# A change to a kernel

A Trainium2 kernel in Tile for eight cores. Each change is traced through the code before it is run; then its result is given, and at the end why.

## The inputs

From the reference program:

~~~python
D_MODEL = 1024
BATCH = 1
SEQ = 2048
DEPTH = 1
CONV_CH = D_MODEL // 2
CONV_K = 31
CONV_GROUPS = 8
POOL_CH = D_MODEL // 2
POOL_WINDOWS = (2, 4, 8, 16)
N_POOL_GROUPS = len(POOL_WINDOWS)
POOL_GROUP_CH = POOL_CH // N_POOL_GROUPS
POOL_GROUP_OUT = D_MODEL // N_POOL_GROUPS
N_BRANCH = 2
COL_A_VAL = CONV_CH
COL_A_GATE = 2 * CONV_CH
COL_POOL = 2 * CONV_CH + POOL_CH
COL_GATE_A = COL_POOL + D_MODEL
IN_COLS = COL_POOL + N_BRANCH * D_MODEL
D_FF = ((8 * D_MODEL // 3 + 127) // 128) * 128
FFN_K = 3
ALPHA = (2.0 * DEPTH) ** 0.25
BETA = (8.0 * DEPTH) ** -0.25
LN_EPS = 1e-5
N_MOD = 6
kernel_name = "hybrid_conformer_pool_deepnorm_adaln_block"
_drawn_inputs = setup_float32
def setup_float32(seed: int = 0) -> dict:
    key = jax.random.key(0)
    ks = jax.random.split(key, 24)
    f32 = jnp.float32
    L = DEPTH
    def nrm(k, shape, scale):
        return jax.random.normal(k, shape, f32) * scale
    def gain(k, shape):
        return 1.0 + 0.05 * jax.random.normal(k, shape, f32)
    return {
        "x": jax.random.normal(ks[0], (BATCH, SEQ, D_MODEL), f32),
        "c": jax.random.normal(ks[1], (BATCH, D_MODEL), f32),
        "w_ada": nrm(ks[2], (L, D_MODEL, N_MOD * D_MODEL), 0.5 * D_MODEL ** -0.5),
        "b_ada": nrm(ks[3], (L, N_MOD * D_MODEL), 0.02),
        "w_in": nrm(ks[4], (L, D_MODEL, IN_COLS), D_MODEL ** -0.5),
        "w_dw_a": nrm(ks[5], (L, CONV_K, CONV_CH), CONV_K ** -0.5),
        "b_dw_a": nrm(ks[6], (L, CONV_CH), 0.02),
        "ln_a_g": gain(ks[7], (L, CONV_CH)),
        "ln_a_b": nrm(ks[8], (L, CONV_CH), 0.02),
        "w_pw_a": nrm(ks[9], (L, CONV_CH, D_MODEL), BETA * CONV_CH ** -0.5),
        "w_pool": nrm(ks[10], (L, N_POOL_GROUPS, POOL_GROUP_CH, POOL_GROUP_OUT), BETA * POOL_GROUP_CH ** -0.5),
        "pool_scale": gain(ks[11], (L, D_MODEL)),
        "w_out": nrm(ks[12], (L, D_MODEL, D_MODEL), BETA * D_MODEL ** -0.5),
        "ln1_g": gain(ks[13], (L, D_MODEL)),
        "ln1_b": nrm(ks[14], (L, D_MODEL), 0.02),
        "w_up": nrm(ks[15], (L, D_MODEL, 2 * D_FF), BETA * D_MODEL ** -0.5),
        "w_dw_f": nrm(ks[16], (L, FFN_K, 2 * D_FF), FFN_K ** -0.5),
        "b_dw_f": nrm(ks[17], (L, 2 * D_FF), 0.02),
        "w_down": nrm(ks[18], (L, D_FF, D_MODEL), BETA * D_FF ** -0.5),
        "ln2_g": gain(ks[19], (L, D_MODEL)),
        "ln2_b": nrm(ks[20], (L, D_MODEL), 0.02),
    }
def setup_float32(seed=0):
    import zlib
    import numpy as np
    out = dict(_drawn_inputs(seed))
    spreads = {}
    factors = {'b_ada': 8.0,
     'b_dw_a': 8.0,
     'ln_a_g': 33.883,
     'ln_a_b': 64.0,
     'pool_scale': 24.919,
     'ln1_b': 2.865,
     'b_dw_f': 28.287,
     'ln2_b': 2.95}
    for name, (base, spread) in spreads.items():
        noise = np.random.default_rng([zlib.crc32(name.encode()), seed]).standard_normal(out[name].shape)
        drawn = base * np.exp(spread * noise) if base else spread * noise
        out[name] = __import__('jax').numpy.asarray(drawn.astype(out[name].dtype))
    for name, factor in factors.items():
        out[name] = (out[name] * factor).astype(out[name].dtype)
    return out
def setup_inputs():
    return {k: jnp.asarray(v).astype(jnp.bfloat16) for k, v in setup_float32(0).items()}
~~~

## The kernel

This version passes the check below.

~~~python
import numpy as np
import ml_dtypes
from concourse.libnrt import ArmIdentity
from concourse.kernels.custom_comms.operand import get_peer_info
import concourse.bass as bass
import concourse.tile as tile
from concourse import mybir
BF = mybir.dt.bfloat16
F32 = mybir.dt.float32
AF = mybir.ActivationFunctionType
OP = mybir.AluOpType
ALPHA = 2.0 ** 0.25
EPS = 1e-5
NT = 256
HALO = 32
T = NT + HALO
NFF = 22
D = 1024
GROUPS = [list(range(8))]
BY_LOGICAL = {ArmIdentity(k, n=128).logical: ArmIdentity(k, n=128).pa for k in range(128)}
def input_shard_spec():
    return {"x": (None, ("core_a", "core_b", "hbm"), None)}
def consts():
    bf = ml_dtypes.bfloat16
    ident = np.eye(128, dtype=np.float32)
    i4 = np.zeros((128, 32), np.float32)
    for p in range(128):
        i4[p, p % 32] = 1
    esel = np.zeros((128, 32), np.float32)
    for s in range(4):
        for q in range(8):
            j = 30 - 4 * q - s
            if j >= 0:
                esel[j, s * 8 + q] = 0.5
    shared = np.concatenate([ident, i4, esel], axis=1).astype(bf)
    fid = np.zeros((128, 132), np.float32)
    for p in range(128):
        for m in range(128):
            fid[p, m] = p % 32 == m % 32
        fid[p, 128 + p // 32] = 1
    per = np.zeros((8, 128, 1 + 2 + 64), np.float32)
    for r in range(8):
        per[r, :, 0] = 0.0 if r == 0 else 1.0
        if r > 0:
            for j in range(2):
                per[r, 2 * (r - 1) + j, 1 + j] = 1.0
        for gi, w in enumerate((2, 4, 8, 16)):
            for t in range(16):
                per[r, :, 3 + gi * 16 + t] = w / min(t + 1, w) if r == 0 else 1.0
    return shared, per, fid
def kernel(tc, ins, outs):
    nc = tc.nc
    out = outs[0]
    shared_np, per_np, fid_np = consts()
    shared_d = nc.inline_tensor(shared_np, name="c_shared")
    per_d = nc.inline_tensor(per_np, name="c_per")
    fid_d = nc.inline_tensor(fid_np, name="c_fid")
    x = ins["x"]
    SYNC = mybir.DependencyInfo(mybir.DependencyClass.Sync, mybir.DependencyReason.DATA)
    def after(later, earlier):
        tc.add_manual_dep(later.ins, earlier.ins.name, SYNC, reason="queue depth")
    with tc.sbuf_pool(name="w", bufs=10) as wp, tc.sbuf_pool(name="k", bufs=1) as kp, \
            tc.sbuf_pool(name="d", bufs=2) as dp, tc.sbuf_pool(name="b", bufs=2) as bp, tc.sbuf_pool(name="e", bufs=3) as ep, \
            tc.tile_pool(name="dram", bufs=1, space=bass.MemoryType.DRAM) as hp, tc.psum_pool(name="ps", bufs=8) as pp, tc.manual_schedule():
        def bank(shape, dt=F32, name="bank"):
            return pp.tile(shape, dt, tag="bank", name=name)
        c_sb = kp.tile([128, 8], BF, name="c_sb")
        nc.scalar.dma_start(out=c_sb[:], in_=ins["c"][0, :].rearrange("(p j) -> p j", j=8))
        pid_act = nc.scalar.partition_id()
        wa1 = kp.tile([128, 8, 256], BF, name="wa1")
        nc.scalar.dma_start(out=wa1[:], in_=ins["w_ada"][0, :, bass.ds(pid_act * 256, 256)].rearrange("(p j) n -> p j n", j=8))
        nc.scalar.preload_act_table_set("gelu_apprx_tanh_and_others")
        xt = kp.tile([128, 2, D], BF, name="xt")
        for i in range(2):
            nc.sync.dma_start(out=xt[:, i, :], in_=x[0, 128 * i:128 * i + 128, :])
        csh = kp.tile([128, 192], BF, name="csh")
        nc.sync.dma_start(out=csh[:], in_=shared_d[:, :])
        wdw = kp.tile([31, 512], BF, name="wdw")
        nc.sync.dma_start(out=wdw[:], in_=ins["w_dw_a"][0])
        pid = nc.sync.partition_id()
        ba = kp.tile([128, 6], BF, name="ba")
        nc.sync.dma_start(out=ba[:, 0:2], in_=ins["b_ada"][0, bass.ds(pid * 256, 256)].rearrange("(p b) -> p b", b=2))
        nc.sync.dma_start(out=ba[:, 2:6], in_=ins["b_ada"][0, bass.ds(2048 + pid * 512, 512)].rearrange("(p b) -> p b", b=4))
        ident = csh[:, 0:128]
        i4 = csh[:, 128:160]
        esel = csh[:, 160:192]
        mhalf = kp.tile([128, 4], F32, name="mhalf")
        nc.vector.memset(mhalf[:], -0.5)
        ones_b = kp.tile([128, 1], BF, name="ones_b")
        nc.vector.memset(ones_b[:], 1.0)
        th_c = kp.tile([128, 8], F32, name="th_c")
        nc.scalar.activation(th_c[:], c_sb[:], AF.Tanh, scale=0.5)
        sc_f = kp.tile([128, 8], F32, name="sc_f")
        sc = kp.tile([128, 8], BF, name="sc")
        st = kp.tile([128, 2, 2, 6], F32, name="st")
        mv = kp.tile([128, 2, 2], F32, name="mv")
        rs = kp.tile([128, 4], F32, name="rs")
        ve = kp.tile([128, 4], F32, name="ve")
        xh = kp.tile([128, 2, D], BF, name="xh", tag="xh")
        def bn(i, h):
            nc.vector.bn_stats(st[:, i, h, :], xt[:, i, 512 * h:512 * h + 512])
        def aggr(i):
            nc.vector.bn_aggr(mv[:, i, :], st[:, i].rearrange("p h f -> p (h f)"))
        def veps(i):
            nc.vector.tensor_scalar(ve[:, i:i + 1], mv[:, i, 1:2], EPS, None, OP.add)
        def xpow(i):
            n = 128
            nc.gpsimd.tensor_tensor(rs[0:n, i:i + 1], ve[0:n, i:i + 1], mhalf[0:n, 0:1], OP.pow)
        def xnorm(i):
            n = 128
            nc.vector.tensor_scalar(xh[0:n, i, :], xt[0:n, i, :], mv[0:n, i, 0:1], rs[0:n, i:i + 1], OP.subtract, OP.mult)
        def matvec(wa, nb, boff, name):
            ps = bank([128, nb], name=f"ps_{name}")
            wv_ = wa.rearrange("p j (m b) -> p j b m", b=nb)
            for b in range(nb):
                for j in range(8):
                    nc.tensor.matmul(ps[:, b:b + 1], wv_[:, j, b, :], sc[:, j:j + 1], start=j == 0, stop=j == 7)
            mine = kp.tile([128, nb], F32, name=f"mine_{name}")
            last = nc.vector.tensor_tensor(mine[:], ps[:], ba[:, boff:boff + nb], OP.add)
            return mine, last
        def gather(nb, name, work):
            every = kp.tile([128, 8, nb], F32, name=f"every_{name}")
            with tc.collective(replica_groups=GROUPS, shared_outs=[every[:]], sems=1) as cc:
                mine, last = work()
                inc = cc.remote_dma_broadcast_einops(every[:], mine[:], remote_sem=cc.sems[0], repeat="R p f -> S p R f")
                cc.wait_inc(cc.sems[0], inc, acquire=[every[:]])
            return every[:].rearrange("p r b -> p (r b)"), last
        def warm(n, cols):
            ps = bank([128, 512], name="warm")
            for _ in range(n):
                nc.tensor.matmul(ps[:, 0:cols], xt[:, 1, 0:128], xt[:, 1, 0:cols], start=True, stop=True)
        def conv_weights():
            psw = bank([128, 16, 8], name="psw")
            for s in range(4):
                for g in range(16):
                    nc.tensor.matmul(psw[32 * s:32 * s + 32, g, :], wdw[:, 32 * g:32 * g + 32], esel[0:31, 8 * s:8 * s + 8],
                                     start=True, stop=True, tile_position=(0, 32 * s), skip_group_check=True)
            wv = kp.tile([128, 16, 8], BF, name="wv")
            nc.scalar.copy(wv[:], psw[:])
            return wv
        def conv_matrix(wv):
            wd_t = bp.tile([128, 4096], BF, tag="big", name="wd")
            wd = wd_t[:].rearrange("p (g q c) -> p g q c", g=16, q=8)
            nc.gpsimd.tensor_tensor(wd.rearrange("p g q c -> p (g q) c"),
                                    i4.unsqueeze(1).broadcast_to([128, 128, 32]),
                                    wv[:].rearrange("p g q -> p (g q)").unsqueeze(2).broadcast_to([128, 128, 32]), OP.mult)
            return wd
        xv = xh[:].rearrange("p i (r c b) -> p i r b c", r=4, b=2)
        pxs = {}
        for ks in ((0, 1), (2, 3), (4, 5), (6,), (7,)):
            ps = bank([128, len(ks), NT], BF, name="ps_xT")
            for n, k in enumerate(ks):
                pxs[k] = ps[:, n, :]
        kord = (0, 2, 1, 4, 3, 5, 6, 7)
        def xT(i):
            for k in range(8):
                nc.tensor.transpose(pxs[k][:, 128 * i:128 * i + 128], xv[:, i, k // 2, k % 2, :], ident)
        wds = []
        def first_work():
            bn(0, 0)
            bn(0, 1)
            bn(1, 0)
            aggr(0)
            nc.vector.scalar_tensor_tensor(sc_f[:], th_c[:], 1.0, c_sb[:], OP.add, OP.mult)
            veps(0)
            nc.vector.tensor_scalar(sc[:], sc_f[:], 0.5, None, OP.mult)
            bn(1, 1)
            xpow(0)
            aggr(1)
            veps(1)
            xpow(1)
            xnorm(0)
            wds.append(conv_weights())
            warm(2, 512)
            r = matvec(wa1[:], 2, 0, "m1")
            xnorm(1)
            warm(1, 384)
            xT(0)
            return r
        ev1, mine1_done = gather(2, "m1", first_work)
        wd = conv_matrix(wds[0])
        xT(1)
        queue = []
        def stream(out_, in_, gate=None, depth=3):
            d = nc.sync.dma_start(out=out_, in_=in_)
            if gate is not None:
                after(d, gate)
            if len(queue) >= depth:
                after(d, queue[-depth])
            queue.append(d)
        def wpiece(name):
            return wp.tile([128, 4096], BF, tag="w", name=name)
        w_in = ins["w_in"][0].rearrange("(r p b) n -> p r b n", p=128, b=2)
        def kview(t, nk, n):
            return t.rearrange("p (k n) -> p k n", k=nk, n=n)
        wvg = []
        for i in range(2):
            t = wpiece(f"wvg{i}")
            tv = t[:].rearrange("p (h r b n) -> p h r b n", h=2, r=4, b=2)
            for h in (1, 0):
                for b in range(2):
                    stream(tv[:, h, :, b], w_in[:, :, b, 512 * h + 256 * i:512 * h + 256 * i + 256],
                           gate=mine1_done if len(queue) == 3 else None, depth=5)
            wvg.append(t[:].rearrange("p (h k n) -> p h k n", h=2, k=8))
        cper = kp.tile([128, 67], F32, name="cper")
        nc.sync.dma_start(out=cper[:], in_=per_d[bass.ds(pid, 1), :, :].rearrange("o p f -> (o p) f"))
        mask = cper[:, 0:1]
        wcol = {}
        for i, name in enumerate(("wp", "ga0", "ga1", "gb0", "gb1")):
            if i == 3:
                wa2 = wpiece("wa2")
                for q in range(4):
                    stream(wa2[:].rearrange("p (k n) -> p k n", k=8)[:, 2 * q:2 * q + 2],
                           ins["w_ada"][0, :, bass.ds(2048 + pid * 512, 512)].rearrange("(p j) n -> p j n", j=8)[:, 2 * q:2 * q + 2],
                           depth=4)
            t = wpiece(name)
            c0 = 1024 + 512 * i
            for b in range(2):
                for q in range(2):
                    stream(t[:].rearrange("p (r b n) -> p r b n", r=4, b=2)[:, 2 * q:2 * q + 2, b],
                           w_in[:, 2 * q:2 * q + 2, b, c0:c0 + 512], depth=4)
            wcol[name] = t[:].rearrange("p (k n) -> p k n", k=8)
            if i == 0:
                va = kp.tile([12, 128], BF, name="va")
                for q, n in enumerate(("b_dw_a", "ln_a_g", "ln_a_b")):
                    nc.sync.dma_start(out=va[4 * q:4 * q + 4, :], in_=ins[n][0].rearrange("(k p) -> k p", p=128))
        rows = {}
        def row(n):
            rows[n] = kp.tile([128, D], BF, name=f"row_{n}")
            nc.sync.dma_start(out=rows[n][:], in_=ins[n][0:1, :].partition_broadcast(128))
        wpool = kp.tile([128, 4, 256], BF, name="wpool")
        nc.sync.dma_start(out=wpool[:], in_=ins["w_pool"][0].rearrange("g c d -> c g d"))
        row("pool_scale")
        wo = []
        def load_wo(i):
            t = wpiece(f"wo{i}")
            stream(t[:].rearrange("p (k n) -> p k n", k=4),
                   ins["w_out"][0, 512 * i:512 * i + 512, :].rearrange("(k p) n -> p k n", p=128), depth=2)
            wo.append(t)
        load_wo(0)
        wpw = wpiece("wpw")
        stream(wpw[:].rearrange("p (k n) -> p k n", k=4), ins["w_pw_a"][0].rearrange("(k p) n -> p k n", p=128), depth=2)
        load_wo(1)
        row("ln1_g")
        row("ln1_b")
        vf = kp.tile([44, 4, 128], BF, name="vf")
        for j in range(3):
            nc.sync.dma_start(out=vf[:, j, :], in_=ins["w_dw_f"][0, j].rearrange("(k p) -> k p", p=128))
        nc.sync.dma_start(out=vf[:, 3, :], in_=ins["b_dw_f"][0].rearrange("(k p) -> k p", p=128))
        wup, wdn = [], []
        w_up = ins["w_up"][0].rearrange("(r p b) n -> p r b n", p=128, b=4)
        def load_up(i):
            t = wpiece(f"wup{i}")
            tv = t[:].rearrange("p (h r b n) -> p h r b n", h=2, r=2, b=4)
            for h in range(2):
                for r in range(2):
                    stream(tv[:, h, r], w_up[:, r, :, 2816 * h + 256 * i:2816 * h + 256 * i + 256], depth=7)
            wup.append(t[:].rearrange("p (h k n) -> p h k n", h=2, k=8))
        def load_down(i):
            t = wpiece(f"wdn{i}")
            nk = 4 if i < 5 else 2
            stream(t[:, 0:nk * 1024].rearrange("p (k n) -> p k n", k=nk),
                   ins["w_down"][0, 512 * i:512 * i + 128 * nk, :].rearrange("(k p) n -> p k n", p=128), depth=4)
            wdn.append(t)
        hT = kp.tile([128, 8, NT], BF, name="hT", tag="hT")
        sc1p = kp.tile([128, 8], F32, name="sc1p")
        nc.vector.tensor_scalar(sc1p[:], ev1[:, 8:16], 1.0, None, OP.add)
        for k in kord:
            src = pxs[k]
            if k in (0, 1, 4, 5, 7):
                nc.vector.tensor_scalar(hT[:, k, :], src, sc1p[:, k:k + 1], ev1[:, k:k + 1], OP.mult, OP.add)
            else:
                nc.scalar.activation(hT[:, k, :], src, AF.Identity, bias=ev1[:, k:k + 1], scale=sc1p[:, k:k + 1])
        def proj(w, t0, n, ps):
            for k in kord:
                nc.tensor.matmul(ps, w[:, k, :], hT[:, k, t0:t0 + n], start=k == 0, stop=k == 7)
        ya = kp.tile([128, 4, T], BF, name="ya")
        ysend = kp.tile([128, 4, HALO], BF, name="ysend")
        yrecv = kp.tile([128, 4, HALO], BF, name="yrecv")
        usend = kp.tile([128, 4, 16], F32, name="usend")
        urecv = kp.tile([128, 4, 16], F32, name="urecv")
        def ring(cc, dst, src, sem):
            for arm in tc.SwitchCoreId([mybir.EngineType.Pool], n=128):
                rank = arm.logical % 8
                peer = get_peer_info(arm.pa, BY_LOGICAL[arm.logical - rank + (rank + 1) % 8])
                engines = [b for b in range(16) if peer.peer_dma_mask >> b & 1][:8]
                cc.remote_dma(dst[:], src[:], remote_sem=sem, pid=peer.peer_pid,
                              routing_id=peer.peer_routing_id, dma_engine_mask=sum(1 << b for b in engines))
            cc.wait_inc(sem, 8, acquire=[dst[:]])
        u_t = kp.tile([128, 4, T], F32, name="u", tag="t_u")
        sA_t = kp.tile([128, 4, T], F32, name="sA", tag="t_sA")
        sB_t = kp.tile([128, 4, T], F32, name="sB", tag="t_sB")
        u, sA, sB = u_t[:], sA_t[:], sB_t[:]
        selb = kp.tile([16, 2], BF, name="selb")
        R = kp.tile([128, 4, 4, T], BF, name="R", tag="f")
        every2 = kp.tile([128, 8, 4], F32, name="every_m2")
        y = kp.tile([128, 2, 4, NT], BF, name="y", tag="y")
        vaT = kp.tile([128, 12], F32, name="vaT")
        def conv_vectors():
            psv = bank([128, 12], BF, name="psv")
            nc.tensor.transpose(psv[:], va[:], ident[0:12, 0:12])
            nc.scalar.copy(vaT[:, 0:4], psv[:, 0:4])
            nc.scalar.mul(vaT[:, 4:12], psv[:, 4:12], 0.5)
        def conv(k):
            ps = bank([128, NT], name="pconv")
            for q in range(8):
                for g in range(4):
                    nc.tensor.matmul(ps[32 * g:32 * g + 32, :], wd[:, 4 * k + g, q, :],
                                     R[:, k, g, HALO - 4 * q:HALO - 4 * q + NT], start=q == 0, stop=q == 7,
                                     tile_position=(0, 32 * g), skip_group_check=True)
            nc.scalar.activation(y[:, 0, k, :], ps[:], AF.Identity, bias=vaT[:, k:k + 1])
            nc.scalar.activation(y[:, 1, k, :], ps[:], AF.Square, bias=vaT[:, k:k + 1])
        def halos_and_m2(cc):
            for c in range(4):
                w = wvg[c // 2]
                c0 = (c % 2) * 128
                pg = bank([128, NT], name="pg")
                proj(w[:, 1, :, c0:c0 + 128], 0, NT, pg[:])
                pv = bank([128, NT], name="pv")
                proj(w[:, 0, :, c0:c0 + 128], 0, NT, pv[:])
                tg = dp.tile([128, NT], BF, name="tg")
                nc.scalar.activation(tg[:], pg[:], AF.Tanh, scale=0.5)
                nc.vector.scalar_tensor_tensor(ya[:, c, HALO:T], tg[:], 1.0, pv[:], OP.add, OP.mult)
            nc.vector.tensor_copy(ysend[:], ya[:, :, NT:T])
            ring(cc, yrecv, ysend, cc.sems[0])
            for c in range(4):
                pu = bank([128, NT], name="pu")
                proj(wcol["wp"][:, :, 128 * c:128 * c + 128], 0, NT, pu[:])
                nc.scalar.copy(u[:, c, HALO:T], pu[:])
            nc.scalar.copy(usend[:], u[:, :, T - 16:T])
            ring(cc, urecv, usend, cc.sems[1])
            nc.vector.tensor_copy(selb[:], cper[0:16, 1:3])
            for sh in range(4):
                for g in range(4):
                    nc.vector.tensor_copy(R[32 * sh:32 * sh + 32, :, g, HALO + sh:T], ya[32 * g:32 * g + 32, :, HALO:T - sh])
            nc.vector.tensor_scalar(ya[:, :, 0:HALO], yrecv[:], mask, None, OP.mult)
            for sh in range(4):
                for g in range(4):
                    nc.vector.tensor_copy(R[32 * sh:32 * sh + 32, :, g, sh:HALO + sh], ya[32 * g:32 * g + 32, :, 0:HALO])
            gates(0, 1)
            conv_vectors()
            conv(0)
            nc.gpsimd.tensor_tensor(u[:, :, 16:HALO], urecv[:], mask.unsqueeze(2).broadcast_to([128, 4, 16]), OP.mult)
            pool_sum(0)
            mine, _ = matvec(wa2[:].rearrange("p (k n) -> p k n", k=8), 4, 2, "m2")
            inc = cc.remote_dma_broadcast_einops(every2[:], mine[:], remote_sem=cc.sems[2], repeat="R p f -> S p R f")
            cc.wait_inc(cc.sems[2], inc, acquire=[every2[:]])
            for lev in range(1, 4):
                pool_sum(lev)
        def pool_sum(lev):
            sh = 1 << lev
            lo = 15 + (2 << lev)
            nxt, cur = (sA, sB)[lev % 2], (u, sA, sB, sA)[lev]
            nc.gpsimd.tensor_tensor(nxt[:, lev:4, lo:T], cur[:, lev:4, lo:T], cur[:, lev:4, lo - sh:T - sh], OP.add)
        tab_t = bp.tile([128, 4096], BF, tag="big", name="tab")
        tab = tab_t[:].rearrange("p (a m t) -> p a m t", a=2, m=8)
        def gate_half(ab, i, half, mid=None):
            w = wcol[("ga0", "ga1", "gb0", "gb1")[2 * ab + half]]
            ps = bank([128, 4, 128], name="pgate")
            for mm in range(4):
                proj(w[:, :, 128 * mm:128 * mm + 128], 128 * i, 128, ps[:, mm, :])
                if mm == 2 and mid is not None:
                    mid()
            nc.scalar.activation(tab[:, ab, 4 * half:4 * half + 4, 128 * i:128 * i + 128], ps[:], AF.Tanh, scale=0.5)
        def gates(ab, i):
            gate_half(ab, i, 0)
            gate_half(ab, i, 1)
        with tc.collective(replica_groups=GROUPS, shared_outs=[yrecv[:], urecv[:], every2[:]], sems=3) as cc:
            halos_and_m2(cc)
        ev2 = every2[:].rearrange("p r b -> p (r b)")
        for k in range(1, 4):
            conv(k)
        gb = kp.tile([128, 16], BF, name="gb")
        nc.vector.tensor_scalar(gb[:, 0:8], ev2[:, 0:8], 0.5 / ALPHA, None, OP.mult)
        nc.vector.tensor_scalar(gb[:, 8:16], ev2[:, 24:32], 1.0 / ALPHA, None, OP.mult)
        sc2p = kp.tile([128, 8], F32, name="sc2p")
        nc.vector.tensor_scalar(sc2p[:], ev2[:, 16:24], 1.0, None, OP.add)
        sh2 = ev2[:, 8:16]
        sh2m = kp.tile([128, 8], F32, name="sh2m")
        nc.vector.tensor_scalar(sh2m[:], sh2, mask, None, OP.mult)
        pl = kp.tile([128, 4, NT], BF, name="pl")
        def pooled(g):
            sw = sA if g % 2 == 0 else sB
            nc.vector.tensor_tensor(sw[:, g, HALO:HALO + 16], sw[:, g, HALO:HALO + 16], cper[:, 3 + 16 * g:19 + 16 * g], OP.mult)
            nc.vector.scalar_tensor_tensor(pl[:, g, :], sw[:, g, HALO:T], 1.0 / (2 << g), u[:, g, HALO:T], OP.mult, OP.subtract)
        wpl = kp.tile([128, 4, 256], BF, name="wpl")
        def pool_weights():
            nc.gpsimd.tensor_tensor(wpl[:].rearrange("p g d -> p (g d)"), wpool[:].rearrange("p g d -> p (g d)"),
                                    rows["pool_scale"][:], OP.mult)
        pooled(0)
        pooled(1)
        gate_half(1, 1, 0)
        pst = bank([128, 2, 2], name="pst")
        for i in range(2):
            for j in range(2):
                for k in range(4):
                    nc.tensor.matmul(pst[:, i, j:j + 1], y[:, j, k, 128 * i:128 * i + 128], ones_b[:], start=k == 0, stop=k == 3)
        sst = kp.tile([128, 2, 2], F32, name="sst")
        nc.vector.tensor_scalar(sst[:], pst[:], 1.0 / 512, None, OP.mult)
        m2t = kp.tile([128, 2], F32, name="m2t")
        nc.vector.tensor_tensor(m2t[:], sst[:, :, 0], sst[:, :, 0], OP.mult)
        vt = kp.tile([128, 2], F32, name="vt")
        nc.vector.tensor_tensor(vt[:], sst[:, :, 1], m2t[:], OP.subtract)
        nc.vector.tensor_scalar(vt[:], vt[:], 0.0, EPS, OP.max, OP.add)
        pooled(2)
        rr = kp.tile([128, 2], F32, name="rr")
        nc.gpsimd.tensor_tensor(rr[:], vt[:], mhalf[:, 0:2], OP.pow)
        rb = kp.tile([128, 2, 2], BF, name="rb")
        nc.vector.scalar_tensor_tensor(rb[:, 1, :], sst[:, :, 0], -1.0, rr[:], OP.mult, OP.mult)
        nc.vector.tensor_copy(rb[:, 0, :], rr[:])
        grow = kp.tile([128, 2, D], BF, name="grow")
        def grow_mm(gi):
            res = []
            for r in range(2):
                ps = bank([128, 128, 4], name="ps_g")
                for b in range(4):
                    k = 8 * gi + 4 * r + b
                    nc.tensor.matmul(ps[:, :, b], gb[:, k:k + 1].broadcast_to([128, 128]), ident, start=True, stop=True)
                res.append(ps)
            return res
        def grow_copy(gi, res):
            for r in range(2):
                nc.scalar.copy(grow[:, gi, 512 * r:512 * r + 512], res[r][:].rearrange("p n b -> p (n b)"))
        grow_copy(0, grow_mm(0))
        g2 = hp.tile([1, D], BF, name="g2")
        nc.sync.dma_start(out=g2[:].rearrange("o (r p b) -> p (o r) b", r=2, b=4),
                            in_=gb[:, 8:16].rearrange("p (r b) -> p r b", r=2))
        for i in range(4):
            load_up(i)
        nc.sync.dma_start(out=grow[:, 1, :], in_=g2[:].partition_broadcast(128))
        for i in range(5):
            load_up(i + 4)
            load_down(i)
        for i in range(9, 11):
            load_up(i)
        load_down(5)
        def prescale(eng, t, k0, k1, gi, c0=0):
            v = t[:, 1024 * k0:1024 * k1].rearrange("p (k n) -> p k n", n=1024)[:, :, c0:]
            eng.tensor_tensor(v, v, grow[:, gi:gi + 1, c0:].broadcast_to([128, k1 - k0, D - c0]), OP.mult)
        prs = bank([128, 2, 2, 128], name="prs")
        RS = kp.tile([128, 2, 2, 128], BF, name="RS")
        def stat_rows():
            for i in (1, 0):
                for j in range(2):
                    nc.tensor.matmul(prs[:, i, j, :], rb[:, j, i:i + 1].broadcast_to([128, 128]), ident, start=True, stop=True)
            for i in (1, 0):
                nc.scalar.copy(RS[:, i], prs[:, i])
        gate_half(1, 1, 1, stat_rows)
        ya2 = kp.tile([128, 4, NT], BF, name="ya2")
        x1 = kp.tile([128, 2, D], BF, name="x1")
        def spare(i, h, name):
            if i == 1:
                return kp.tile([128, 4, 128], BF, name=name)[:]
            return x1[:, h // 2, 512 * (h % 2):512 * (h % 2) + 512].rearrange("p (k t) -> p k t", k=4)
        t1 = [spare(i, 0, "t1") for i in range(2)]
        t2 = [spare(i, 1, "t2") for i in range(2)]
        z = [spare(i, 2, "z") for i in range(2)]
        def ynorm_t(i):
            ts = slice(128 * i, 128 * i + 128)
            nc.vector.tensor_tensor(t1[i], y[:, 0, :, ts], RS[:, i, 0:1, :].broadcast_to([128, 4, 128]), OP.mult)
            nc.vector.tensor_tensor(t1[i], t1[i], RS[:, i, 1:2, :].broadcast_to([128, 4, 128]), OP.add)
        def ynorm_z(i):
            if i == 1:
                ynorm_t(1)
            for k in range(4):
                nc.vector.tensor_scalar(z[i][:, k, :], t1[i][:, k, :], vaT[:, 4 + k:5 + k], vaT[:, 8 + k:9 + k], OP.mult, OP.add)
            nc.scalar.activation(t2[i], z[i], AF.Tanh)
        def ynorm_y(i):
            nc.vector.scalar_tensor_tensor(ya2[:, :, 128 * i:128 * i + 128], t2[i], 1.0, z[i], OP.add, OP.mult)
        pool_weights()
        for w in wo:
            prescale(nc.gpsimd, w, 0, 4, 0, 512)
        ynorm_z(1)
        ynorm_t(0)
        ynorm_y(1)
        gate_half(0, 0, 0)
        ynorm_z(0)
        pooled(3)
        gate_half(0, 0, 1)
        nc.gpsimd.tensor_scalar(tab[:, 0, 4:8, 0:128], tab[:, 0, 4:8, 0:128], 1.0, None, OP.add)
        ynorm_y(0)
        mg = kp.tile([128, 8, NT], BF, name="mg")
        wpwv = wpw[:].rearrange("p (k n) -> p k n", k=4)
        def merge_mm(i, part=(0, 4)):
            ts = slice(128 * i, 128 * i + 128)
            res = {}
            for m in part:
                pb = bank([128, 4, 128], name="pb")
                pa = bank([128, 4, 128], name="pa")
                for mm in range(4):
                    mi = m + mm
                    nc.tensor.matmul(pb[:, mm, :], wpl[:, mi // 2, (mi % 2) * 128:(mi % 2) * 128 + 128], pl[:, mi // 2, ts], start=True, stop=True)
                for mm in range(4):
                    for k in range(4):
                        nc.tensor.matmul(pa[:, mm, :], wpwv[:, k, 128 * (m + mm):128 * (m + mm) + 128], ya2[:, k, ts], start=k == 0, stop=k == 3)
                res[m] = (pa, pb)
            return res
        def merge_dve(i, m, banks, fill=None):
            ts = slice(128 * i, 128 * i + 128)
            pa, pb = banks[m]
            mb = dp.tile([128, 4, 128], BF, name="mb")
            nc.vector.scalar_tensor_tensor(mb[:], tab[:, 1, m:m + 4, ts], 1.0, pb[:], OP.add, OP.mult)
            if fill is not None:
                fill()
            ma = kp.tile([128, 4, 128], BF, name="ma", tag="ma")
            nc.vector.scalar_tensor_tensor(ma[:], tab[:, 0, m:m + 4, ts], 1.0, pa[:], OP.add, OP.mult)
            nc.vector.tensor_tensor(mg[:, m:m + 4, ts], ma[:], mb[:], OP.add)
        xh2 = kp.tile([128, 2, D], BF, name="xh2", tag="xh")
        h2 = kp.tile([128, 8, NT + 2], BF, name="h2")
        x2v = xh2[:].rearrange("p i (r c b) -> p i r b c", r=2, b=4)
        pm = [[None, None], [None, None]]
        def outproj(i, k0, k1, hs=(0, 1)):
            for h in hs:
                if k0 == 0:
                    pm[i][h] = bank([128, 512], name="pm")
                    if h == 1:
                        nc.tensor.matmul(pm[i][h][:], ident, xt[:, i, 512 * h:512 * h + 512], start=True, stop=False)
            for h in hs:
                for k in range(k0, k1):
                    nc.tensor.matmul(pm[i][h][:], mg[:, k, 128 * i:128 * i + 128],
                                     wo[k // 4][:, (k % 4) * 1024 + 512 * h:(k % 4) * 1024 + 512 * h + 512],
                                     start=k == 0 and h == 0, stop=k == 7)
                if h == 0 and k1 == 8:
                    r = dp.tile([128, 512], F32, name="lt", tag="lt")
                    nc.vector.tensor_tensor(r[:], pm[i][h][:], grow[:, 0, 0:512], OP.mult)
                    nc.vector.tensor_tensor(r[:], r[:], xt[:, i, 0:512], OP.add)
                    pm[i][h] = r
        mstat = [kp.tile([128, 2, 2, 6], F32, name=f"ms{i}") for i in range(2)]
        magg = [kp.tile([128, 2, 4], F32, name=f"ma_{i}") for i in range(2)]
        def ln_pow(i, n, eps):
            s_, a_ = mstat[i], magg[i]
            nc.vector.bn_aggr(a_[:, n, 0:2], s_[:, n].rearrange("p h f -> p (h f)"))
            nc.vector.tensor_scalar(a_[:, n, 2:3], a_[:, n, 1:2], eps, None, OP.add)
            nc.gpsimd.tensor_tensor(a_[:, n, 3:4], a_[:, n, 2:3], mhalf[:, 0:1], OP.pow)
        def mid_stats(i):
            for h in range(2):
                nc.vector.bn_stats(mstat[i][:, 0, h, :], pm[i][h][:])
            ln_pow(i, 0, EPS / ALPHA ** 2)
        def mid_first(i):
            a_ = magg[i]
            lt = [pm[i][0], dp.tile([128, 512], BF, name="ltb", tag="ltb")]
            nb = dp.tile([128, 1], F32, name="nb0")
            nc.vector.scalar_tensor_tensor(lt[0][:], pm[i][0][:], a_[:, 0, 0:1], rows["ln1_g"][:, 0:512], OP.subtract, OP.mult)
            nc.vector.scalar_tensor_tensor(nb[:], a_[:, 0, 0:1], -1.0, a_[:, 0, 3:4], OP.mult, OP.mult)
            nc.scalar.activation(lt[1][:], pm[i][1][:], AF.Identity, bias=nb[:], scale=a_[:, 0, 3:4])
            return nb, lt
        def mid_affine(i, lt, first=None, fill=None):
            a_ = magg[i]
            sl = [slice(512 * h, 512 * h + 512) for h in range(2)]
            nc.vector.scalar_tensor_tensor(x1[:, i, sl[0]], lt[0][:], a_[:, 0, 3:4], rows["ln1_b"][:, sl[0]], OP.mult, OP.add)
            nc.vector.tensor_tensor(lt[1][:], lt[1][:], rows["ln1_g"][:, sl[1]], OP.mult)
            if first is not None:
                first()
            nc.vector.bn_stats(mstat[i][:, 1, 0, :], x1[:, i, sl[0]])
            nc.vector.tensor_tensor(x1[:, i, sl[1]], lt[1][:], rows["ln1_b"][:, sl[1]], OP.add)
            nc.vector.bn_stats(mstat[i][:, 1, 1, :], x1[:, i, sl[1]])
            ln_pow(i, 1, EPS)
            if fill is not None:
                fill()
        def mid_norm(i):
            a_ = magg[i]
            for h in range(2):
                sl = slice(512 * h, 512 * h + 512)
                nc.vector.tensor_scalar(xh2[:, i, sl], x1[:, i, sl], a_[:, 1, 0:1], a_[:, 1, 3:4], OP.subtract, OP.mult)
        def h2T_mm(i):
            ps = [bank([128, 4, 128], BF, name="ps_h2") for _ in range(2)]
            for k in range(8):
                nc.tensor.transpose(ps[k % 2][:, k // 2, :], x2v[:, i, k // 4, k % 4, :], ident)
            return ps
        def h2T_evac(i, ps):
            dst = slice(2 + 128 * i, 130 + 128 * i)
            for k in range(8):
                src = ps[k % 2][:, k // 2, :]
                if k % 2 == 0:
                    nc.vector.tensor_scalar(h2[:, k, dst], src, sc2p[:, k:k + 1], sh2[:, k:k + 1], OP.mult, OP.add)
                else:
                    nc.scalar.activation(h2[:, k, dst], src, AF.Identity, bias=sh2[:, k:k + 1], scale=sc2p[:, k:k + 1])
        mm1 = merge_mm(1)
        merge_dve(1, 0, mm1)
        merge_dve(1, 4, mm1)
        mm0 = merge_mm(0, (0,))
        ma = [kp.tile([128, 4, 128], BF, name=f"ma{h}", tag=("ma", "ma_h")[h]) for h in range(2)]
        mb = [dp.tile([128, 4, 128], BF, name="mb") for _ in range(2)]
        pa, pb = mm0[0]
        nc.vector.scalar_tensor_tensor(ma[0][:], tab[:, 0, 0:4, 0:128], 1.0, pa[:], OP.add, OP.mult)
        outproj(1, 0, 8)
        gate_half(1, 0, 0)
        mm0.update(merge_mm(0, (4,)))
        mid_stats(1)
        nb, lt = mid_first(1)
        nc.scalar.copy(ma[1][:], mm0[4][0][:])
        gate_half(1, 0, 1)
        def merge_a():
            nc.vector.scalar_tensor_tensor(mb[0][:], tab[:, 1, 0:4, 0:128], 1.0, mm0[0][1][:], OP.add, OP.mult)
            nc.gpsimd.tensor_tensor(mg[:, 0:4, 0:128], ma[0][:], mb[0][:], OP.add)
            nc.gpsimd.tensor_tensor(ma[1][:], ma[1][:], tab[:, 0, 4:8, 0:128], OP.mult)
        def merge_b():
            nc.vector.scalar_tensor_tensor(mb[1][:], tab[:, 1, 4:8, 0:128], 1.0, mm0[4][1][:], OP.add, OP.mult)
        mid_affine(1, lt, merge_a, merge_b)
        outproj(0, 0, 4)
        mid_norm(1)
        nc.vector.tensor_tensor(mg[:, 4:8, 0:128], ma[1][:], mb[1][:], OP.add)
        hal = kp.tile([16, D], BF, name="hal")
        with tc.collective(replica_groups=GROUPS, shared_outs=[hal[:]], sems=1) as cc:
            inc = cc.remote_dma_broadcast_einops(hal[:], xh2[126:128, 1, :], remote_sem=cc.sems[0], repeat="R p f -> S (R p) f")
            cc.wait_inc(cc.sems[0], inc, acquire=[hal[:]])
        psf = bank([128, 4, 44], BF, name="psf")
        for j in range(4):
            nc.tensor.transpose(psf[:, j, :], vf[:, j, :], ident[0:44, 0:44])
        vfT = kp.tile([128, 4, 44], F32, name="vfT")
        nc.scalar.copy(vfT[:], psf[:])
        hp1 = h2T_mm(1)
        h2T_evac(1, hp1)
        outproj(0, 4, 8)
        mid_stats(0)
        f = kp.tile([128, NFF, NT], BF, name="f", tag="f")
        def up_mm(ps, j, h, c0, c1):
            w = wup[j // 2]
            for k in range(8):
                nc.tensor.matmul(ps, w[:, h, k, (j % 2) * 128:(j % 2) * 128 + 128], h2[:, k, c0:c1],
                                 start=k == 0, stop=k == 7)
        early = [(j, h) for j in range(9) for h in (1, 0)]
        pre = [kp.tile([128, 8, T], BF, name=f"pre{i}", tag=f"t_{n}") for i, n in enumerate(("u", "sA", "sB"))]
        upre = {jh: pre[n // 8][:, n % 8, 0:NT + 2] for n, jh in enumerate(early)}
        def rest_mm(jh):
            ps = bank([128, 130], name="pup0")
            up_mm(ps[:], *jh, 0, 130)
            return ps
        def early_mm(jh):
            ps = bank([128, 128], name="pup1")
            up_mm(ps[:], *jh, 130, 258)
            return jh, ps
        def early_copy(jh, ps):
            nc.scalar.copy(upre[jh][:, 130:258], ps[:])
        def rest_copy(jh, ps):
            nc.scalar.copy(upre[jh][:, 0:130], ps[:])
        for jh in early[:4]:
            early_copy(*early_mm(jh))
        nb, lt = mid_first(0)
        for jh in early[4:8]:
            early_copy(*early_mm(jh))
        mid_affine(0, lt)
        mid_norm(0)
        for jh in early[8:15]:
            early_copy(*early_mm(jh))
        ph = bank([128, 8, 2], name="ph")
        halv = hal[:].rearrange("q (r c b) -> q r b c", r=2, b=4)
        for k in range(8):
            nc.tensor.matmul(ph[:, k, :], halv[:, k // 4, k % 4, :], selb[:], start=True, stop=True)
        hp0 = h2T_mm(0)
        late = [early_mm(jh) for jh in early[15:]]
        hh = kp.tile([128, 8, 2], F32, name="hh")
        nc.vector.tensor_tensor(hh[:], ph[:], sc2p[:].unsqueeze(2).broadcast_to([128, 8, 2]), OP.mult)
        nc.vector.tensor_tensor(h2[:, :, 0:2], hh[:], sh2m[:].unsqueeze(2).broadcast_to([128, 8, 2]), OP.add)
        h2T_evac(0, hp0)
        for e in late:
            early_copy(*e)
        for jh in early[:2]:
            ps = rest_mm(jh)
            if jh[1]:
                rest_copy(jh, ps)
            else:
                nc.vector.tensor_copy(upre[jh][:, 0:130], ps[:])
        for i in range(5):
            for k in range(0, 4, 2):
                prescale(nc.gpsimd, wdn[i], k, k + 2, 1)
        def up_full(j, h):
            if (j, h) in upre:
                return upre[j, h]
            ps = bank([128, NT + 2], name="pup")
            up_mm(ps[:], j, h, 0, 258)
            return ps[:]
        def tap(out_, u_, k, m):
            nc.vector.scalar_tensor_tensor(out_[:], u_[:, k:k + NT], vfT[:, k, m:m + 1], out_[:], OP.mult, OP.add)
        pend = None
        order = [j for e in range(9) for j in (e, e + 9)] + list(range(18, NFF))
        for at, j in enumerate(order):
            mg_, mv_ = NFF + j, j
            rests = [(jh, rest_mm(jh)) for jh in ((j + 1, 1), (j + 1, 0)) if jh in upre]
            ug = up_full(j, 1)
            uv = up_full(j, 0)
            g = ep.tile([128, NT], BF, name="fg")
            nc.scalar.activation(g[:], ug[:, 2:NT + 2], AF.Identity, bias=vfT[:, 3, mg_:mg_ + 1], scale=vfT[:, 2, mg_:mg_ + 1])
            v = ep.tile([128, NT], BF, name="fv")
            nc.scalar.activation(v[:], uv[:, 2:NT + 2], AF.Identity, bias=vfT[:, 3, mv_:mv_ + 1], scale=vfT[:, 2, mv_:mv_ + 1])
            split = (j, 0) not in upre and j % 3 != 0
            if split:
                v1 = ep.tile([128, NT], BF, name="fv1")
                nc.scalar.mul(v1[:], uv[:, 1:NT + 1], vfT[:, 1, mv_:mv_ + 1])
            for e in rests:
                rest_copy(*e)
            if pend is not None:
                pj, pg_, pv_ = pend
                gl = dp.tile([128, NT], BF, name="gl")
                nc.scalar.activation(gl[:], pg_[:], AF.Gelu_apprx_tanh)
            tap(g, ug, 1, mg_)
            tap(v, uv, 0, mv_)
            tap(g, ug, 0, mg_)
            if split:
                nc.vector.tensor_tensor(v[:], v[:], v1[:], OP.add)
            else:
                tap(v, uv, 1, mv_)
            if pend is not None:
                nc.vector.tensor_tensor(f[:, pj, :], gl[:], pv_[:], OP.mult)
            pend = (j, g, v)
        pj, pg_, pv_ = pend
        gl = dp.tile([128, NT], BF, name="gl")
        nc.scalar.activation(gl[:], pg_[:], AF.Gelu_apprx_tanh)
        nc.vector.tensor_tensor(f[:, pj, :], gl[:], pv_[:], OP.mult)
        prescale(nc.gpsimd, wdn[5], 0, 2, 1)
        pieces = [(0, 64, 2), (64, 64, 2)] + [(t0, 32, 4) for t0 in range(128, NT, 32)]
        last = len(pieces) - 1
        outv = out[0].rearrange("(r t) d -> t r d", r=8)
        def down(q):
            t0, n, ways = pieces[q]
            i, m0, d = t0 // 128, t0 % 128, D // ways
            ps = bank([128, d], name="pd")
            if q >= 2:
                for h in range(ways):
                    nc.tensor.matmul(ps[n * h:n * h + n, :], ident[:, m0:m0 + n], x1[:, i, d * h:d * h + d],
                                     start=True, stop=False, tile_position=(0, n * h), skip_group_check=True)
            for j in range(NFF):
                for h in range(ways):
                    o = (j % 4) * 1024 + d * h
                    nc.tensor.matmul(ps[n * h:n * h + n, :], f[:, j, t0:t0 + n], wdn[j // 4][:, o:o + d],
                                     start=j == 0 and q < 2, stop=j == NFF - 1, tile_position=(0, n * h), skip_group_check=True)
            return ps
        recs = []
        for q in range(2):
            rec_t = wpiece(f"rec{q}")
            recs.append(rec_t[:].rearrange("p (r d) -> p r d", r=8))
        rec_t = wpiece("rec2")
        for h in range(2):
            recs.append(rec_t[:, 2048 * h:2048 * h + 2048].rearrange("p (r d) -> p r d", r=8))
        rec_t = wpiece("rec4")
        recs.append(rec_t[:, 0:2048].rearrange("p (r d) -> p r d", r=8))
        rec_t = bp.tile([128, 4096], BF, tag="big", name="rec4")
        recs.append(rec_t[:, 0:2048].rearrange("p (r d) -> p r d", r=8))
        epsr = kp.tile([1, 152], F32, name="epsr")
        nc.gpsimd.memset(epsr[:, 0:128], 1.0)
        nc.gpsimd.memset(epsr[:, 128:152], 0.0)
        nc.gpsimd.memset(epsr[:, 128:152].rearrange("p (s e) -> p s e", e=3)[:, :, 2], EPS / ALPHA ** 2 * 128)
        fid = kp.tile([128, 132], F32, name="fid")
        nc.sync.dma_start(out=fid[:], in_=fid_d[:, :])
        row2 = {}
        for n in ("ln2_g", "ln2_b"):
            for ways in (2, 4):
                m, d = 128 // ways, D // ways
                t = kp.tile([128, d], BF, name=f"row_{n}{ways}")
                for h in range(ways):
                    nc.sync.dma_start(out=t[m * h:m * h + m, :], in_=ins[n][0:1, d * h:d * h + d].partition_broadcast(m))
                row2[n, ways] = t
        x1p = kp.tile([128, 2, 512], BF, name="x1p", tag="xh")
        for q in range(2):
            t0, n, ways = pieces[q]
            for h in range(ways):
                nc.sync.dma_start(out=x1p[n * h:n * h + n, q, :], in_=x1[t0 % 128:t0 % 128 + n, t0 // 128, 512 * h:512 * h + 512])
        def endstats(q, ps):
            ways = pieces[q][2]
            if q < 2:
                r = dp.tile([128, 512], F32, name="lt", tag="lt")
                nc.vector.tensor_tensor(r[:], ps[:], x1p[:, q, :], OP.add)
            else:
                r = ps
            sw = dp.tile([128, 4, 6], F32, name="esw")
            if q < last:
                nc.vector.bn_stats(sw[:, 0, :], r[:])
                have = 1
                while have < ways:
                    span = 64 // have
                    for p in range(0, 128, 2 * span):
                        nc.vector.tensor_copy(sw[p:p + span, have:2 * have, :], sw[p + span:p + 2 * span, 0:have, :])
                        nc.vector.tensor_copy(sw[p + span:p + 2 * span, have:2 * have, :], sw[p:p + span, 0:have, :])
                    have *= 2
            else:
                s_ = dp.tile([128, 6], F32, name="es")
                nc.vector.bn_stats(s_[:], r[:])
                nc.vector.tensor_tensor(sw[:, 0:ways, :], s_[:].unsqueeze(1).broadcast_to([128, ways, 6]),
                                        fid[:, 128:132].unsqueeze(2).broadcast_to([128, ways, 6]), OP.mult)
            return r, sw
        def endln(q, r, sw, cc):
            t0, n, ways = pieces[q]
            d = D // ways
            a_ = dp.tile([128, 4], F32, name="ea")
            if q < last:
                nc.vector.bn_aggr(a_[:, 0:2], sw[:, 0:ways, :].rearrange("p w s -> p (w s)"))
                nc.vector.tensor_scalar(a_[:, 2:3], a_[:, 1:2], EPS / ALPHA ** 2, None, OP.add)
                ve_ = a_[:, 2:3]
            else:
                pg = bank([128, 24], name="pgm")
                nc.tensor.matmul(pg[:], epsr[:, 0:128], epsr[:, 128:152], start=True, stop=False)
                nc.tensor.matmul(pg[:], fid[:, 0:128], sw[:].rearrange("p w s -> p (w s)"), start=False, stop=True)
                nc.vector.bn_aggr(a_[:, 0:2], pg[:])
                ve_ = a_[:, 1:2]
            nc.gpsimd.tensor_tensor(a_[:, 3:4], ve_, mhalf[:, 0:1], OP.pow)
            t = r if q < 2 else dp.tile([128, 512], F32, name="lt", tag="lt")
            nc.vector.scalar_tensor_tensor(t[:, 0:d], r[:], a_[:, 0:1], row2["ln2_g", ways][:], OP.subtract, OP.mult)
            o = recs[q][:, 0, :]
            nc.vector.scalar_tensor_tensor(o, t[:, 0:d], a_[:, 3:4], row2["ln2_b", ways][:], OP.mult, OP.add)
            engines = [mybir.EngineType.Pool]
            if q < 2 or q == last:
                engines += [mybir.EngineType.SP, mybir.EngineType.Activation]
            for arm in tc.SwitchCoreId(engines, n=128):
                rank = arm.logical % 8
                if rank:
                    peer = get_peer_info(arm.pa, BY_LOGICAL[arm.logical - rank])
                    cc.remote_dma(recs[q][:, rank, :], o, remote_sem=cc.sems[q], pid=peer.peer_pid,
                                  routing_id=peer.peer_routing_id, dma_engine_mask=peer.peer_dma_mask)
                else:
                    if q == 0:
                        cc.wait_entry_barrier(synchronizes=recs)
                    for w in {0: (0,), 1: (1,), last: range(2, last + 1)}.get(q, ()):
                        collect(cc, arm, w)
        def collect(cc, arm, q):
            t0, n, ways = pieces[q]
            d = D // ways
            inc = 0
            for r in range(1, 8):
                inc += bin(get_peer_info(BY_LOGICAL[arm.logical + r], arm.pa).peer_dma_mask).count("1")
            cc.wait_inc(cc.sems[q], inc, acquire=[recs[q]])
            for h in range(ways):
                (nc.sync if (h < 2 if q == last else h % 2) else nc.scalar).dma_start(
                    out=outv[t0:t0 + n, :, d * h:d * h + d], in_=recs[q][n * h:n * h + n, :, :])
        with tc.collective(replica_groups=GROUPS, shared_outs=recs, sems=6) as cc:
            for q in range(6):
                ps = down(q)
                endln(q, *endstats(q, ps), cc)
~~~

## The check

Each version is built for the chip and then run in the instruction-level simulator with its race detector on. The run must end, and the outputs must be finite and agree with the reference within bounds. A version can fail by a data race, a semaphore race, a deadlock, NaN or inf, wrong values, a read of memory that it has not written, or a refusal by the build. The simulator fills memory that was never written with NaN and refuses most reads of bytes that still belong to an earlier tile. Tile gives a tile its slot at its first write; tiles of one tag take their slots in the order in which the code first writes them, while other ready work may be reordered; a deadlock over slots is found when the kernel is built.

## Change 1, to the kernel above

~~~diff
--- before.py
+++ after.py
@@ -415,7 +415,10 @@
                 ps = bank([128, 128, 4], name="ps_g")
                 for b in range(4):
                     k = 8 * gi + 4 * r + b
-                    nc.tensor.matmul(ps[:, :, b], gb[:, k:k + 1].broadcast_to([128, 128]), ident, start=True, stop=True)
+                    for g in range(4):
+                        rg = slice(32 * g, 32 * g + 32)
+                        nc.tensor.matmul(ps[:, rg, b], gb[rg, k:k + 1].broadcast_to([32, 128]), ident[rg, rg], start=True, stop=True,
+                                         tile_position=(32 * g, 0), skip_group_check=True)
                 res.append(ps)
             return res
         def grow_copy(gi, res):
~~~

### Trace

1. The diff has one hunk, inside `grow_mm(gi)`. One matmul per `(r, b)`, with K=128, M=128 and N=128, becomes four with K=32, M=128 and N=32. Each reads `gb[rg, k:k + 1]` and `ident[rg, rg]`, writes `ps[:, rg, b]`, and carries `tile_position=(32 * g, 0)` and `skip_group_check=True`. The buffers touched are `gb`, `csh` (through `ident`) and the two `ps_g` banks. No tag, semaphore or tile is added.

2. Are the shapes and values right? The old output was `ps[m, n, b]` = sum over p of `gb[p, k]` times `ident[p, n]`, which is `gb[n, k]`. In the new form with g=0, p runs 0..31 and n runs 0..31, giving `gb[n, k]` in columns 0..31. With g=2, p and n run 64..95. With g=3 they run 96..127. The identity's off-diagonal blocks are zero, so dropping them loses nothing. All 128 n are covered for each b, and both r give k = 0..3 and 4..7 for the only call, `grow_mm(0)`. The arithmetic is the same.

3. Are the operands legal? Both inputs of each matmul start at partition 32g, which matches row position 32g. The output starts at partition 0, which matches column position 0. The four positions are 0, 32, 64 and 96. The output `ps[:, rg, b]` has 32 fp32 elements at a step of 4, and `[128, 128, 4]` fp32 is 2048 bytes per partition, exactly one bank. Nothing is out of bounds.

4. Does `start=True` on every piece lose data? By the Trainium skill's PSUM page, `first_mm` clears the written bits of the bank over the quadrants written, but not the data. Every column is written once by one piece, with no later accumulation onto it. For r=0, b=0, g=1, the clear drops the bits of columns written by g=0 while their values stay. The 16 pieces per bank therefore leave complete data, and `grow_copy` reads initialized bytes.

5. Who writes the sources first? `gb[:, 0:8]` is written by `nc.vector.tensor_scalar(gb[:, 0:8], ev2[:, 0:8], 0.5 / ALPHA, ...)` before this point. `csh` is loaded by DMA at the start. The narrower reads lie inside those writes.

6. What orders the four pieces against each other? For r=0, b=0 the issue is: g=0 in row tile 0, g=1 in row tile 32, g=2 in row tile 64, g=3 in row tile 96. All four write partitions 0..127 of the same bank, so all four quadrants. No accumulation or read links one to the next, and the columns are disjoint, so there is no data dependency. The loop contains no wait.

7. Is TensorE's queue order enough? The skill's TensorE page describes matmuls on different row groups as running concurrently in the array, with starts about 4 ns apart. Its PSUM page says different row tiles cannot access the same PSUM bank at the same time, and that software must synchronize them. It reports that two TensorE writes from different row tiles of one tiling mode into one bank and quadrant raise the collision error at 4 or more fp32 columns per matmul. Each piece here writes 32 columns. The builder gives two TensorE instructions on one bank queue order only, and that does not separate row tiles of one tiling mode.

8. Does a later trip avoid it? For r=0, b=1 the sequence again goes 0, 32, 64, 96, preceded by row tile 96 of b=0. In r=1 the bank changes, but its own 16 pieces share that bank. The last trip, r=1, b=3, repeats the pattern with k=7. Every bank therefore holds adjacent pieces from different row tiles.

9. Does the older tiled code show the same pattern? `conv_weights`, `conv` and `down` use `(0, 32 * s)`, `(0, 32 * g)` and `(0, n * h)`: row position 0 always, with disjoint output partitions per column tile. Column tiles in disjoint partitions are permitted to share a bank. The new positions vary the row and keep the same 128 partitions, which is the opposite case.

10. The values, operands, written bytes and slots close. What remains open is adjacent TensorE writes from different row tiles into one bank and the same quadrants, unordered beyond issue. It occurs in both `ps_g` banks on every schedule, since the pieces are issued consecutively. The forecast is a reported PSUM bank conflict, before any wrong number is compared.

Verdict before the run: it fails with a data race (chance of passing: 10 in 100).

### Result

The version failed with a data race.

~~~text
concourse.bass_interp.WorkerRaceCondition: Worker process crashed during simulation: 1 (exit code 1), 2 (exit code 1), 3 (exit code 1), 5 (exit code 1), 6 (exit code 1), 8 (exit code 1)
Worker 1 raised bass_rust.PsumBankConflict: PSUM bank conflict (core 0): PE WRITE(ps_g_1127) and the earlier PE WRITE(ps_g_1127) both use PSUM bank 4, partitions 0-31, and nothing orders them: the earlier instruction is PE instruction #938 and engine PE is only synchronized with PE instructions through #840. PSUM collision: two Tensor Engine matmuls from different row tiles (stationary operands at SBUF partitions 0 and 32, tiling mode 32x128) write the same PSUM bank quadrant (partitions 0-127 and 0-127) without ordering. The PE array runs different row tiles of one tiling mode concurrently; o [cut]
Prior Instruction I-1128 :  PE Matmult out=[dt.float32@ps_g_1127_set:[[512, 128], [4, 32]]] in=[dt.bfloat16@csh_126_set:[[192, 32], [1, 32]], dt.bfloat16@gb_1048_set:[[16, 32], [0, 128]]] start_tensor_calc=True stop_tensor_calc=True tile_size=(32, 128) tile_position=(0, 0) ldweights=False  layer=timed_kernel
Current Instruction I-1129 :  PE Matmult out=[dt.float32@ps_g_1127_set+128:[[512, 128], [4, 32]]] in=[dt.bfloat16@csh_126_set+6176:[[192, 32], [1, 32]], dt.bfloat16@gb_1048_set+512:[[16, 32], [0, 128]]] start_tensor_calc=True stop_tensor_calc=True tile_size=(32, 128) tile_position=(32, 0) ldweights=False  layer=timed_kernel
Prior Instruction Traceback:
File "kernel.py", line 427, in kernel
grow_copy(0, grow_mm(0))
File "kernel.py", line 420, in grow_mm
nc.tensor.matmul(ps[:, rg, b], gb[rg, k:k + 1].broadcast_to([32, 128]), ident[rg, rg], start=True, stop=True,
~~~

## Trying a fix

Steps 6 and 7 found this fault: I-1128 at position (0, 0) and I-1129 at (32, 0) both write bank 4 of `ps_g_1127`, PE being synchronized only through #840, short of #938. A repair must give each row tile its own PSUM tile.

~~~diff
--- before.py
+++ after.py
@@ -412,17 +412,18 @@
         def grow_mm(gi):
             res = []
+            for g in range(4):
+                res.append(bank([128, 2, 32, 4], name="ps_g"))
             for r in range(2):
-                ps = bank([128, 128, 4], name="ps_g")
                 for b in range(4):
                     k = 8 * gi + 4 * r + b
                     for g in range(4):
                         rg = slice(32 * g, 32 * g + 32)
-                        nc.tensor.matmul(ps[:, rg, b], gb[rg, k:k + 1].broadcast_to([32, 128]), ident[rg, rg], start=True, stop=True,
+                        nc.tensor.matmul(res[g][:, r, :, b], gb[rg, k:k + 1].broadcast_to([32, 128]), ident[rg, rg], start=True, stop=True,
                                          tile_position=(32 * g, 0), skip_group_check=True)
-                res.append(ps)
             return res
         def grow_copy(gi, res):
-            for r in range(2):
-                nc.scalar.copy(grow[:, gi, 512 * r:512 * r + 512], res[r][:].rearrange("p n b -> p (n b)"))
+            gv = grow[:, gi, :].rearrange("p (r g c) -> p g r c", r=2, g=4)
+            for g in range(4):
+                nc.scalar.copy(gv[:, g, :, :], res[g][:].rearrange("p r n b -> p r (n b)"))
         grow_copy(0, grow_mm(0))
         g2 = hp.tile([1, D], BF, name="g2")
~~~

Each bank now receives pieces from one row tile only, so queue order suffices inside it. Four banks of the eight are held until the four copies, and no copy waits for a later matmul, so no slot deadlock is expected. Columns map to 512r + 128g + 4n + b, as before, and all 1024 are covered. The small risks are the rearranged view and a tiling-mode switch next to the gate matmuls. Chance of passing: 90 in 100.

The patched version passed the check.

The patched version passed the check; on a chip it was not run. The patch cures the fault: each row tile writes a bank of its own, and the 32-row split of the change stays whole. A PSUM tile for each row tile is one repair and not the only one, as the try's "must" has it: the rule also allows a shared bank where a wait on the earlier matmul's completion orders the two writes. It gives up two more PSUM banks, four `ps_g` tiles in place of two, and needs four copies of 256 columns in place of two of 512. No other printed matmul uses a row position other than 0, so no other place needs mending.

## Why change 1 failed

The rule is the one on the Trainium skill's PSUM page: different row tiles of one tiling mode may not write one bank and quadrant at the same time, and TensorE's queue order does not separate them. Before the change each matmul of `grow_mm` used all 128 rows, so no two row tiles existed and queue order was enough.

A chip would be harmed too: the page reports measured collisions (error 1004) for two row tiles of one tiling mode at 4 or more fp32 columns per matmul, and these write 32. This kernel on a chip: not run.

The trace in hindsight. The forecast was right. Step 7 decided it, with the shared bank and partitions of step 6; step 9 rightly separated the column tiling of `conv_weights`, `conv` and `down` from row tiling. These three steps hold.

Recounted: 128·4 fp32 is 2048 bytes; 16 pieces per bank; k runs 0..3 and 4..7; row tiles 0, 32, 64, 96. The result settles what step 10 left open: the conflict is reported, and between the first two pieces. The failed run did not test the value argument of steps 2 and 4. The patched version keeps the same products in separate banks, and its outputs agreed with the reference within bounds.

To carry over. When a matmul is split along the contraction into row tiles by `tile_position=(32 * g, 0)`, check that no two row tiles write one PSUM bank and quadrant unless a wait or an explicit drain orders the writes. A bank for each row tile meets this; disjoint columns of one bank do not suffice, and neither does queue order.
